# Two-layer trunk: Winograd-blocked feed-forward layers, token mixers and RMS norms

A Trainium2 kernel in Tile, and a series of changes to it. Each change is traced through the code, then its result is given.

The kernel keeps the residual in four SBUF tiles `xt` and runs, per layer, a feed-forward block, a set of mixers and a second feed-forward block. Each feed-forward block uses a seven-product two-by-two block scheme in `up` and `down`, with operands split into F32R high and low parts and three matmuls for each pair of split operands. A `Norm` object squares halves of `xt` on the Scalar engine, forms the inverse root, scales on Vector into one of two `xn` slots, and transposes on the tensor engine through PSUM into the next operand tiles. The tensor and Pool engines follow code order from `pd` on, and `down` and the opening section also fix the Vector and Activation order. Semaphores and slot waits come from the framework's tracking of every access to a tile.

## The inputs

The reference program's inputs, by name, type and shape:

~~~text
x: float32 [1, 512, 1024]
ffn1_norm: float32 [2, 1024]
ffn1_w1: float32 [2, 1024, 2816]
ffn1_w3: float32 [2, 1024, 2816]
ffn1_w2: float32 [2, 2816, 1024]
mix_norm: float32 [2, 1024]
w_in: float32 [2, 1024, 2048]
conf_conv_w: float32 [2, 31, 256]
conf_conv_b: float32 [2, 256]
conf_ln_g: float32 [2, 256]
conf_ln_b: float32 [2, 256]
sconv_w: float32 [2, 3, 256]
pool_w: float32 [2, 4, 64, 64]
pool_scale: float32 [2, 256]
gmlp_ln_g: float32 [2, 256]
gmlp_ln_b: float32 [2, 256]
gmlp_w_s: float32 [2, 4, 128, 128]
gmlp_b_s: float32 [2, 4, 128]
w_out: float32 [2, 1024, 1024]
ffn2_norm: float32 [2, 1024]
ffn2_w1: float32 [2, 1024, 2816]
ffn2_w3: float32 [2, 1024, 2816]
ffn2_w2: float32 [2, 2816, 1024]
final_norm: float32 [1024]
~~~

## The kernel

This version passes the check below.

~~~python
from contextlib import ExitStack
import numpy as np
import concourse.bass as bass
import concourse.tile as tile
from concourse import mybir
from concourse._compat import with_exitstack
from concourse.masks import make_identity
F32 = mybir.dt.float32
F32R = mybir.dt.float32r
AF = mybir.ActivationFunctionType
ALU = mybir.AluOpType
P = 128
T = 512
D = 1024
KD = D // P
DFF = 2816
KF = DFF // P
KH = KF // 2
DEPTH = 2
EPS = 1e-6
TAPS = 31
NB = T // P
WARM = 24
SUB = [(0, 2), (2, 2), (4, 2), (6, 2), (8, 2), (10, 1)]
MIX_ORDER = (4, 5, 2, 3, 6, 7)
C_CW = 0
C_CB = C_CW + 2 * TAPS
C_CG = C_CB + 2
C_CBB = C_CG + 2
C_SW = C_CBB + 2
C_PS = C_SW + 6
C_LAYER = C_PS + 2
C_IW = DEPTH * C_LAYER
C_R16 = C_IW + 2
C_ALL = C_R16 + 32
@with_exitstack
def trunk(ctx: ExitStack, tc: tile.TileContext, x, par, gains, tab, w13, w2, wi, wg, wo, out):
    nc = tc.nc
    V, S, G, PE = nc.vector, nc.scalar, nc.gpsimd, nc.tensor
    const = ctx.enter_context(tc.tile_pool(name="const", bufs=1))
    acts = ctx.enter_context(tc.tile_pool(name="acts", bufs=1))
    wts = ctx.enter_context(tc.tile_pool(name="wts", bufs=3))
    tmp = ctx.enter_context(tc.tile_pool(name="tmp", bufs=2))
    small = ctx.enter_context(tc.tile_pool(name="small", bufs=2))
    psm = ctx.enter_context(tc.tile_pool(name="psm", bufs=8, space=bass.MemoryType.PSUM))
    mean_w = const.tile([P, P], F32, name="mean_w")
    V.memset(mean_w, 1.0 / 256.0)
    ones = const.tile([P, 4], F32, name="ones")
    V.memset(ones, 1.0)
    expo = const.tile([P, 4], F32, name="expo")
    V.memset(expo, -0.5)
    warm = const.tile([P, 4], F32, name="warm")
    S.activation(warm, ones, AF.Silu)
    xt = [acts.tile([P, D], F32, name=f"x{b}", tag=f"x{b}") for b in range(NB)]
    def load_gain(i):
        g = tmp.tile([P, D], F32, tag="gain", name=f"gain{i}", bufs=1)
        nc.sync.dma_start(g, gains[i])
        return g
    for b in (2, 3):
        nc.sync.dma_start(xt[b], x[b])
    first_gain = load_gain(0)
    ident = const.tile([P, P], F32, name="ident")
    make_identity(nc, ident)
    def bank(name, shape=(P, T)):
        return psm.tile(list(shape), F32, tag="ps", name=name)
    def load(src, shape, name):
        raw = wts.tile(list(shape), F32, tag="raw", name=f"raw_{name}", bufs=6)
        nc.sync.dma_start(raw, src)
        return raw
    def split_w(raw, shape, name, pool=None, tags=("whi", "wlo")):
        pool = pool or wts
        hi = pool.tile(list(shape), F32R, tag=tags[0], name=f"whi_{name}")
        S.copy(hi, raw)
        lo = pool.tile(list(shape), F32R, tag=tags[1], name=f"wlo_{name}")
        V.tensor_tensor(lo, raw, hi.bitcast(F32), ALU.subtract)
        return hi, lo
    def load_w(src, ncol, name):
        return split_w(load(src, (P, ncol), name), (P, ncol), name)
    def mm3(ps, sh, sl, mh, ml, first, last, more=False):
        PE.matmul(ps, sh, mh, start=first, stop=False, skip_group_check=more)
        PE.matmul(ps, sh, ml, start=False, stop=False, skip_group_check=more)
        PE.matmul(ps, sl, mh, start=False, stop=last, skip_group_check=more)
    def rsqrt(v, n, name):
        y = small.tile([P, n], F32, tag=f"ry{n}", name=f"ry_{name}", bufs=4)
        G.tensor_tensor(y, v, expo[:, 0:n], ALU.pow)
        return y
    class Norm:
        def __init__(self, name, index):
            self.name, self.index = name, index
            self.quarters = index % 3 != 1
            self.ss, self.y, self.xn = {}, {}, {}
            self.gain = None
            self.op = {}
            self.t = {}
        def square(self, b, c):
            with tc.high_priority(offset=400):
                if b not in self.ss:
                    self.ss[b] = small.tile([P, 2], F32, tag="ss", name=f"ss_{self.name}{b}", bufs=4)
                sq = tmp.tile([P, T], F32, tag="sq", name=f"sq_{self.name}{b}{c}", bufs=1)
                S.activation(
                    sq, xt[b][:, c * T : (c + 1) * T], AF.Square, scale=1.0 / 32.0,
                    accum_out=self.ss[b][:, c : c + 1],
                )
        def root(self, b):
            with tc.high_priority(offset=400):
                if self.gain is None:
                    self.gain = first_gain if self.index == 0 else load_gain(self.index)
                v = small.tile([P, 1], F32, tag="nv", name=f"nv_{self.name}{b}", bufs=4)
                ss = self.ss[b]
                G.tensor_scalar(v, ss[:, 0:1], ss[:, 1:2], EPS, ALU.add, ALU.add)
                self.y[b] = rsqrt(v, 1, f"{self.name}{b}")
        def scale(self, b):
            if b not in self.y:
                self.root(b)
            with tc.high_priority(offset=400):
                xn = tmp.tile([P, D], F32, tag="xn", name=f"xn_{self.name}{b}")
                V.scalar_tensor_tensor(xn, xt[b], self.y[b], self.gain, ALU.mult, ALU.mult)
                self.xn[b] = xn
        def turned(self, b, q):
            ps = bank(f"pt_{self.name}{b}{q}", (P, 4, P))
            for k in range(4):
                c = (4 * q + k) * P
                PE.transpose(ps[:, k], self.xn[b][:, c : c + P], ident)
            return ps
        def operand(self, key, tag):
            t = acts.tile([P, 2, 4, 256], F32R, tag=tag, name=f"{key}_{self.name}")
            self.op[key] = t[:, 0], t[:, 1]
            return self.op[key]
        def sum_tile(self, key, j):
            self.t[key] = acts.tile([P, 4, 256], F32, tag=f"SU{j}", name=f"{key}f_{self.name}")
            return self.t[key]
        def turn(self, b):
            if not self.quarters:
                with tc.high_priority(offset=400):
                    if "h0" not in self.op:
                        for q in range(2):
                            for e, p in enumerate("hl"):
                                self.op[f"{p}{q}"] = acts.tile(
                                    [P, 4, T], F32R, tag=f"q{2 * q + e}", name=f"g{p}{q}_{self.name}"
                                )
                    s = slice(b * P, (b + 1) * P)
                    for q in range(2):
                        ps = self.turned(b, q)
                        hi, lo = self.op[f"h{q}"], self.op[f"l{q}"]
                        S.copy(hi[:, :, s], ps)
                        V.tensor_tensor(lo[:, :, s], ps, hi[:, :, s].bitcast(F32), ALU.subtract)
                return
            r = b // 2
            s = slice(b % 2 * P, (b % 2 + 1) * P)
            n = f"B{{}}{r + 1}"
            if n.format(1) not in self.op:
                if r == 1:
                    self.operand("B12", "q3")
                    self.operand("B22", "q2")
                    self.sum_tile("B12", 0)
                    self.sum_tile("B22", 1)
                else:
                    self.operand("B11", "q0")
                    self.operand("B21", "q4")
                    self.sum_tile("T4", 3)
            ps = []
            with tc.high_priority(offset=400):
                for q in range(2):
                    ps.append(self.turned(b, q))
                    hi, lo = self.op[n.format(q + 1)]
                    S.copy(hi[:, :, s], ps[q])
                    V.tensor_tensor(lo[:, :, s], ps[q], hi[:, :, s].bitcast(F32), ALU.subtract)
            t = self.t
            if r == 1:
                S.copy(t["B12"][:, :, s], ps[0])
                S.copy(t["B22"][:, :, s], ps[1])
            else:
                t1, t2, t4 = t["B12"][:, :, s], t["B22"][:, :, s], t["T4"][:, :, s]
                V.tensor_tensor(t1, ps[0], t1, ALU.subtract)
                V.scalar_tensor_tensor(t2, t1, -1.0, t2, ALU.mult, ALU.subtract)
                V.scalar_tensor_tensor(t4, t2, -1.0, ps[1], ALU.mult, ALU.subtract)
        def third(self):
            V.tensor_tensor(self.sum_tile("T3", 2), self.t["B22"], self.t["B12"], ALU.subtract)
            self.split("T3", "T3", "q6")
        def split(self, key, of, tag):
            hi, lo = self.operand(key, tag)
            S.copy(hi, self.t[of])
            V.tensor_tensor(lo, self.t[of], hi.bitcast(F32), ALU.subtract)
        def h(self, k):
            return self.op[f"h{k // 4}"][:, k % 4]
        def l(self, k):
            return self.op[f"l{k // 4}"][:, k % 4]
        def last(self, b):
            self.scale(b)
            nc.sync.dma_start(out[b], self.xn[b])
    HALF = (slice(0, 256), slice(256, 512))
    W = (P, 2, 4, P)
    def quarter_of(f, i, m, k, name):
        return load(w13[f, i, m, k], W, f"{name}{i}{m}{k}")
    def up(f, nrm, turns, name, raw=None):
        a = [
            [acts.tile([P, n, T], F32, tag=f"a{h}{j}", name=f"a{h}{j}_{name}") for j, (_, n) in enumerate(SUB)]
            for h in range(2)
        ]
        s1, s2 = {}, {}
        def sums(j):
            n = SUB[j][1]
            a11, a21 = a[0][j][:, :, HALF[0]], a[0][j][:, :, HALF[1]]
            a22 = a[1][j][:, :, HALF[1]]
            t = acts.tile([P, 2, n, 256], F32, tag=f"SU{j}", name=f"s_{name}{j}")
            s1[j], s2[j] = t[:, 0], t[:, 1]
            V.tensor_tensor(s1[j], a21, a22, ALU.subtract)
            V.tensor_tensor(s2[j], s1[j], a11, ALU.subtract)
            V.tensor_tensor(a21, a11, a21, ALU.subtract)
        i = KH - 1
        if raw is None:
            raw = {(m, k): quarter_of(f, i, m, k, name) for m in range(2) for k in range(2)}
        w = {}
        for n, (m, k) in enumerate(((0, 0), (0, 1), (1, 0), (1, 1))):
            hi = wts.tile(list(W), F32R, tag="whi" if n < 3 else "raw", name=f"whi_{name}{i}{m}{k}", bufs=3 if n < 3 else 6)
            S.copy(hi, raw[m, k])
            lo = wts.tile(list(W), F32R, tag="wlo" if n < 3 else "raw", name=f"wlo_{name}{i}{m}{k}", bufs=3 if n < 3 else 6)
            V.tensor_tensor(lo, raw[m, k], hi.bitcast(F32), ALU.subtract)
            w[m, k] = hi, lo
        ps = {(m, e): bank(f"p{2 * e + 1}_{name}{i}{m}") for m in range(2) for e in range(2)}
        nrm.third()
        for r in (1, 0):
            for m in range(2):
                for n, (x, y) in enumerate(((0, 0), (0, 1), (1, 0))):
                    if (r, m, n) == (1, 1, 1):
                        turns()
                    for e in range(2):
                        for k in range(KD):
                            PE.matmul(
                                ps[m, e][:, HALF[r]], w[m, k // 4][x][:, e, k % 4],
                                nrm.op[f"B{k // 4 + 1}{r + 1}"][y][:, k % 4],
                                start=n == 0 and k == 0, stop=n == 2 and k == KD - 1,
                            )
        for m in range(2):
            sg = tmp.tile([P, T], F32, tag="sg", name=f"sg_{name}{i}{m}", bufs=1)
            S.activation(sg, ps[m, 0], AF.Silu)
            V.tensor_tensor(a[m][-1][:, 0], ps[m, 1], sg, ALU.mult)
        sums(len(SUB) - 1)
        nrm.split("T2", "B22", "q1")
        nrm.split("T1", "B12", "q5")
        nrm.split("T4", "T4", "q3")
        def product(p, wv, key, first, last):
            hi, lo = wv
            g = nrm.op[key]
            for e in range(2):
                for k in range(4):
                    mm3(
                        p[:, e], hi[:, e, k], lo[:, e, k], g[0][:, k], g[1][:, k],
                        first and e == 0 and k == 0, last and k == 3, not first or e == 1,
                    )
        def gate(sg, p1, p3, to, sign):
            S.activation(sg, p1, AF.Silu, scale=sign)
            if sign > 0:
                V.tensor_tensor(to, p3, sg, ALU.mult)
            else:
                V.scalar_tensor_tensor(to, p3, sign, sg, ALU.mult, ALU.mult)
        for i in range(KH - 1):
            j, jj = i // 2, i % 2
            to = {(m, r): a[m][j][:, jj, HALF[r]] for m in range(2) for r in range(2)}
            nm = f"{name}{i}"
            def quarter(m, k, e):
                return load(w13[f, i, m, k], W, f"{nm}{e}")
            a11 = quarter(0, 0, "a")
            p1 = quarter(1, 0, "d")
            G.dma_start(p1, w13[f, i, 1, 1], accum_op=ALU.add)
            a12 = quarter(0, 1, "b")
            a21 = quarter(1, 0, "e")
            G.dma_start(a21, w13[f, i, 0, 0], accum_op=ALU.add)
            a22 = quarter(1, 1, "g")
            def sw(t, m):
                return split_w(t, W, f"{nm}{m}")
            X, Wb, Z = (bank(f"p{x}_{nm}", (P, 2, 256)) for x in "xwz")
            sn = tmp.tile([P, 2, 2, 256], F32, tag="xn", name=f"sn_{nm}")
            s5 = tmp.tile([P, 2, 256], F32, tag="sq", name=f"s5_{nm}", bufs=1)
            product(X, sw(a11, "a"), "B11", True, True)
            S.copy(sn[:, 0], X)
            product(Wb, sw(a12, "b"), "B21", True, True)
            V.tensor_tensor(a11, p1, a11, ALU.add)
            product(X, sw(a11, "c"), "T2", False, True)
            V.tensor_tensor(a12, a11, a12, ALU.add)
            S.copy(sn[:, 1], X)
            V.tensor_tensor(sn[:, 0], Wb, sn[:, 0], ALU.add)
            gate(sn[:, 0, 0], sn[:, 0, 0], sn[:, 0, 1], to[0, 0], 1.0)
            product(Z, sw(p1, "d"), "T1", True, True)
            S.copy(s5, Z)
            product(X, sw(a21, "e"), "T3", False, True)
            V.tensor_tensor(s5, X, s5, ALU.add)
            gate(s5[:, 0], s5[:, 0], s5[:, 1], to[1, 1], -1.0)
            product(Z, sw(a12, "f"), "B22", False, True)
            V.tensor_tensor(sn[:, 1], Z, sn[:, 1], ALU.add)
            gate(sn[:, 1, 0], sn[:, 1, 0], sn[:, 1, 1], to[0, 1], 1.0)
            product(X, sw(a22, "g"), "T4", False, True)
            sg = tmp.tile([P, 256], F32, tag="sg", name=f"sg_{nm}", bufs=1)
            gate(sg, X[:, 0], X[:, 1], to[1, 0], -1.0)
            if jj == 1:
                sums(j)
        return a, s1, s2
    def down(f, a, s1, s2, nxt, name, end=False):
        tt = [acts.tile([P, 4, T], F32, tag=f"q{q}", name=f"tt{q}_{name}") for q in range(3)]
        J = len(SUB)
        last = J - 1
        def tview(j):
            n = SUB[j][1]
            return tt[j // 2][:, (j % 2) * 2 : (j % 2) * 2 + n]
        def piece(r, c, j, m):
            k, n = SUB[j]
            return load(w2[f, r, c, :, k : k + n], (P, n, T), f"{name}{m}{j}")
        def add_on(j, r, c):
            k, n = SUB[j]
            G.dma_start(tview(j), w2[f, r, c, :, k : k + n], accum_op=ALU.add)
        def quarter(r, h, j):
            return a[h][j][:, :, HALF[r]]
        steps = []
        for one, two in ("ab", "de", "cf"):
            steps += [(one, 0), (one, 1)]
            for j in range(J - 2):
                steps += [(two, j), (one, j + 2)]
            steps += [(two, J - 2), (two, J - 1)]
        steps += [("g", j) for j in range(J)]
        raws, av, wv, asplits = {}, {}, {}, []
        def fetch(s):
            if s >= len(steps):
                return
            m, j = steps[s]
            where = {"a": (0, 0), "b": (0, 1), "c": (0, 1), "e": (1, 0), "g": (1, 1)}
            if m in where:
                raws[m, j] = piece(*where[m], j, m)
            if m == "c":
                raws["h", j] = piece(1, 1, j, "h")
        def presum(s):
            if s >= len(steps):
                return
            m, j = steps[s]
            if m == "b":
                V.tensor_tensor(tview(j), raws["a", j], raws["b", j], ALU.add)
            elif m == "c":
                V.tensor_tensor(raws["c", j], raws["c", j], raws["h", j], ALU.add)
            elif m == "f":
                V.tensor_tensor(s2[j], s2[j], quarter(0, 1, j), ALU.add)
        def prepare(s):
            if s >= len(steps):
                return
            m, j = steps[s]
            n = SUB[j][1]
            src = {
                "a": lambda: quarter(0, 0, j), "b": lambda: s1[j], "c": lambda: quarter(1, 0, j),
                "d": lambda: s2[j], "e": lambda: quarter(0, 1, j), "f": lambda: quarter(1, 1, j),
                "g": lambda: s2[j],
            }[m]()
            if s % 2 == 0:
                asplits.append(
                    acts.tile([P, 2, 2, 2 * 256], F32R, tag=f"q{4 + s // 2 % 3}", name=f"as_{name}{m}{j}")
                )
            t = asplits[-1]
            hi, lo = (t[:, s % 2, x, : n * 256].rearrange("p (n t) -> p n t", n=n) for x in range(2))
            raw = tview(j) if m in "bdf" else raws[m, j]
            if s % 4 == 3:
                w = acts.tile([P, 2, n, T], F32R, tag="q3", name=f"w_{name}{m}{j}")
                whi, wlo = w[:, 0], w[:, 1]
            else:
                whi = wts.tile([P, n, T], F32R, tag="whi", name=f"whi_{name}{m}{j}")
                wlo = wts.tile([P, n, T], F32R, tag="wlo", name=f"wlo_{name}{m}{j}")
            S.copy(whi, raw)
            S.copy(hi, src)
            V.tensor_tensor(wlo, raw, whi.bitcast(F32), ALU.subtract)
            V.tensor_tensor(lo, src, hi.bitcast(F32), ALU.subtract)
            av[s], wv[s] = (hi, lo), (whi, wlo)
            if m == "b":
                add_on(j, 1, 1)
            elif m == "d":
                add_on(j, 1, 0)
        banks = {}
        def product(s, tiles=(0, 1)):
            m, j = steps[s]
            x = {"a": "x", "d": "x", "c": "x", "b": "z", "g": "z", "e": "w", "f": "r"}[m]
            if x not in banks:
                banks[x] = [bank(f"p{x}{t}_{name}") for t in range(2)]
            n = SUB[j][1]
            more = m in "dcg"
            for t in tiles:
                ts = slice(t * P, (t + 1) * P)
                for i in range(n):
                    mm3(
                        banks[x][t], av[s][0][:, i, ts], av[s][1][:, i, ts], wv[s][0][:, i], wv[s][1][:, i],
                        not more and j == 0 and i == 0, j == last and i == n - 1, more,
                    )
        def add(r, c, t, x, sign):
            b = 2 * r + t
            xs = xt[b][:, c * T : (c + 1) * T]
            V.scalar_tensor_tensor(xs, banks[x][t], 0.5 * sign, xs, ALU.mult, ALU.add)
        def joins(s):
            m, j = steps[s]
            if (m, j) == ("a", last):
                for t in range(2):
                    add(0, 0, t, "x", 1)
            elif (m, j) == ("d", 0):
                for t in range(2):
                    add(1, 1, t, "z", 1)
            elif (m, j) == ("d", last):
                for t in range(2):
                    add(0, 1, t, "x", -1)
            elif (m, j) == ("c", 2):
                for t in range(2):
                    add(0, 0, t, "w", 1)
            elif (m, j) == ("c", 3):
                for t in range(2):
                    nxt.square(t, 0)
            elif (m, j) == ("c", last):
                for t in range(2):
                    add(1, 1, t, "x", -1)
                for t in range(2):
                    add(1, 0, t, "x", 1)
            elif (m, j) == ("f", last - 1):
                for t in range(2):
                    nxt.square(2 + t, 1)
            elif (m, j) == ("f", last):
                for t in range(2):
                    add(1, 0, t, "r", 1)
                for t in range(2):
                    nxt.square(2 + t, 0)
                    nxt.root(2 + t)
            elif (m, j) == ("g", 0):
                for t in range(2):
                    if end:
                        nxt.last(2 + t)
                    else:
                        nxt.scale(2 + t)
        with tc.manual_schedule(engines={mybir.EngineType.DVE, mybir.EngineType.Activation}):
            for s in range(7):
                fetch(s)
            for s in range(2, 5):
                presum(s)
            for s in range(3):
                prepare(s)
            tail = len(steps) - 2
            for s in range(tail):
                fetch(s + 7)
                presum(s + 5)
                prepare(s + 3)
                product(s)
                joins(s)
            if not end:
                for t in range(2):
                    nxt.turn(2 + t)
            for t in range(2):
                for s in (tail, tail + 1):
                    product(s, (t,))
                add(0, 1, t, "z", 1)
                nxt.square(t, 1)
                nxt.root(t)
            for t in range(2):
                if end:
                    nxt.last(t)
                else:
                    nxt.scale(t)
    def ffn(f, nrm, nxt, name, turns, end=False, raw=None):
        down(f, *up(f, nrm, turns, name, raw), nxt, name, end)
    class Scratch:
        def __init__(self, nm):
            self.nm = nm
            self.free = {
                F32: [(f"SU{j}", 2) for j in range(5)] + [("SU5", 1), ("a05", 1), ("a15", 1)]
                + [(f"a{h}{j}", 2) for j in range(3) for h in range(2)],
                F32R: [("q4", 4), ("q5", 4), ("q6", 4), ("a03", 2), ("a13", 2)],
            }
            self.left = {F32: [], F32R: []}
        def __call__(self, name, dt=F32, shape=(P, T)):
            left = self.left[dt]
            if not left:
                tag, n = self.free[dt].pop(0)
                t = acts.tile([P, n, T], dt, tag=tag, name=f"scr_{name}")
                left.extend(t[:, i] for i in range(n))
            flat = left.pop(0)
            if len(shape) == 3:
                flat = flat.rearrange("p (a b) -> p a b", a=shape[1])
            return flat
    def mixers(l, nrm, nxt, turns):
        base = l * C_LAYER
        nm = f"L{l}"
        scratch = Scratch(nm)
        def col(c):
            return pt[:, c : c + 1]
        tg, tw, tp = (scratch(f"tab{i}_{nm}") for i in range(3))
        ws = scratch(f"ws_{nm}", shape=(P, 4, P))
        for i, t in enumerate((tg, tw, tp)):
            nc.sync.dma_start(t, tab[l, i])
        G.affine_select(
            ws, tw.rearrange("p (h t) -> p h t", t=P),
            pattern=[[0, 4], [1, P]], compare_op=ALU.is_ge, fill=0.0, base=0, channel_multiplier=-1,
        )
        def proj_w(mt):
            return load_w(wi[l, mt], D, f"{nm}i{mt}")
        def proj_mm(p, w, c=slice(0, T)):
            for k in range(KD):
                ks = slice(k * P, (k + 1) * P)
                mm3(p[:, c], w[0][:, ks], w[1][:, ks], nrm.h(k)[:, c], nrm.l(k)[:, c], k == 0, k == KD - 1)
        def proj(mt):
            w = proj_w(mt)
            p = bank(f"pi_{nm}{mt}")
            proj_mm(p, w)
            return p
        wgt = []
        for i, home in enumerate(((acts, ("a04", "a14")), (None, ("whi", "wlo")))):
            raw = load(wg[l, :, i * D : (i + 1) * D], (P, D), f"{nm}g{i}")
            wgt.append(split_w(raw, (P, D), f"{nm}g{i}", *home))
        vn = [None, None]
        def values(bp):
            pv = bank(f"pgv_{nm}{bp}", (P, 2, 256))
            for bb in range(2):
                b = 2 * bp + bb
                bs = slice(b * P, (b + 1) * P)
                for k in range(KD):
                    w = wgt[k // 4]
                    c = slice((k % 4) * 256, (k % 4 + 1) * 256)
                    mm3(pv[:, bb, :], nrm.h(k)[:, bs], nrm.l(k)[:, bs], w[0][:, c], w[1][:, c], k == 0, k == KD - 1)
            vt = scratch(f"gv_{nm}{bp}", shape=(P, 2, 256))
            st = small.tile([P, 2, 6], F32, tag="bst", name=f"bst_{nm}{bp}")
            mv = small.tile([P, 2, 2], F32, tag="bmv", name=f"bmv_{nm}{bp}")
            var = small.tile([P, 2], F32, tag="bva", name=f"bva_{nm}{bp}")
            for bb in range(2):
                V.bn_stats(st[:, bb], pv[:, bb])
                V.bn_aggr(mv[:, bb], st[:, bb])
            V.tensor_scalar_add(var, mv[:, :, 1], EPS)
            rs = rsqrt(var, 2, f"gl_{nm}{bp}")
            V.scalar_tensor_tensor(var, mv[:, :, 0], -1.0, rs, ALU.mult, ALU.mult)
            for bb in range(2):
                S.activation(
                    vt[:, bb], pv[:, bb], AF.Identity, bias=var[:, bb : bb + 1], scale=rs[:, bb : bb + 1]
                )
            V.tensor_tensor(vt, vt, tg[:, None, 0:256].broadcast_to([P, 2, 256]), ALU.mult)
            V.tensor_tensor(vt, vt, tg[:, None, 256:512].broadcast_to([P, 2, 256]), ALU.add)
            vn[bp] = vt
        ya = []
        def gated(j, pg, pv):
            g = scratch(f"cg_{nm}{j}")
            S.activation(g, pg, AF.Sigmoid)
            v = scratch(f"cv_{nm}{j}")
            V.tensor_tensor(v, pv, g, ALU.mult)
            ya.append((v, g))
        values(1)
        wgate, wval = proj_w(2), proj_w(0)
        pg, pv = bank(f"pi_{nm}2"), bank(f"pi_{nm}0")
        proj_mm(pg, wgate, HALF[1])
        turns()
        proj_mm(pv, wval, HALF[1])
        proj_mm(pg, wgate, HALF[0])
        proj_mm(pv, wval, HALF[0])
        gated(0, pg, pv)
        pg = proj(3)
        gated(1, pg, proj(1))
        values(0)
        mix = {}
        def pool(j):
            pp = proj(10 + j)
            xp = scratch(f"px_{nm}{j}")
            S.copy(xp, pp)
            bufs = [scratch(f"pw_{nm}{j}{i}") for i in range(2)]
            cur = xp
            for i, w in enumerate((1, 2) if j == 0 else (1, 2, 4, 8)):
                nx = bufs[i % 2]
                if i < (1 if j == 0 else 3):
                    S.copy(nx[:, 0:w], cur[:, 0:w])
                    V.tensor_tensor(nx[:, w:], cur[:, w:], cur[:, : T - w], ALU.add)
                else:
                    S.copy(nx[0:64], cur[0:64])
                    S.copy(nx[64:P, 0:w], cur[64:P, 0:w])
                    V.tensor_tensor(nx[64:P, w:], cur[64:P, w:], cur[64:P, : T - w], ALU.add)
                cur = nx
            d = bufs[0]
            n = slice(0, 16)
            V.tensor_tensor(d[:, n], cur[:, n], pt[:, C_R16 + 16 * j : C_R16 + 16 * j + 16], ALU.mult)
            V.tensor_tensor(d[:, n], d[:, n], xp[:, n], ALU.subtract)
            V.scalar_tensor_tensor(d[:, 16:], cur[:, 16:], col(C_IW + j), xp[:, 16:], ALU.mult, ALU.subtract)
            return d
        def pooled(j, d):
            py = bank(f"py_{nm}{j}")
            PE.matmul(py, tp[:, 256 + j * P : 256 + (j + 1) * P], d, start=True, stop=True)
            hi = scratch(f"yc_{nm}{j}h", F32R)
            S.activation(hi, py, AF.Copy, scale=col(base + C_PS + j))
            lo = scratch(f"yc_{nm}{j}l", F32R)
            V.scalar_tensor_tensor(lo, py, col(base + C_PS + j), hi.bitcast(F32), ALU.mult, ALU.subtract)
            mix[4 + j] = hi, lo
        def split2(t, name):
            hi = scratch(f"{name}h", F32R)
            S.copy(hi, t)
            lo = scratch(f"{name}l", F32R)
            V.tensor_tensor(lo, t, hi.bitcast(F32), ALU.subtract)
            return hi, lo
        def sconv(j, between):
            pc = proj(6 + j)
            c = scratch(f"sc_{nm}{j}")
            S.copy(c, pc)
            px = proj(8 + j)
            between()
            V.tensor_tensor(c, px, c, ALU.mult)
            acc = scratch(f"sa_{nm}{j}")
            for kk in range(3):
                cw = col(base + C_SW + j * 3 + 2 - kk)
                if kk == 0:
                    S.activation(acc, c, AF.Copy, scale=cw)
                else:
                    V.scalar_tensor_tensor(
                        acc[:, kk:], c[:, : T - kk], cw, acc[:, kk:], ALU.mult, ALU.add
                    )
            pb = proj(4 + j)
            V.tensor_tensor(acc, pb, acc, ALU.mult)
            mix[2 + j] = split2(acc, f"yb_{nm}{j}")
        def gating(j):
            pu = proj(12 + j)
            u = scratch(f"gu_{nm}{j}")
            S.copy(u, pu)
            pm = bank(f"pm_{nm}{j}")
            for b in range(NB):
                for hh in range(2):
                    h = 2 * j + hh
                    PE.matmul(
                        pm[hh * 64 : (hh + 1) * 64, b * P : (b + 1) * P],
                        vn[b // 2][:, b % 2, h * 64 : (h + 1) * 64],
                        ws[:, h, :],
                        start=True, stop=True,
                    )
            y = scratch(f"yd_{nm}{j}")
            V.tensor_tensor(
                y.rearrange("p (n t) -> p n t", t=P), pm.rearrange("p (n t) -> p n t", t=P),
                tp[:, None, j * P : (j + 1) * P].broadcast_to([P, NB, P]), ALU.add,
            )
            V.tensor_tensor(y, y, u, ALU.mult)
            mix[6 + j] = split2(y, f"yd_{nm}{j}")
        ds = [pool(j) for j in range(2)]
        for j in range(2):
            sconv(j, lambda: pooled(j, ds[j]))
        for j in range(2):
            gating(j)
        wr, pw = {}, {}
        def fetch(c):
            for i in range(3):
                src = wo[l, c, :, 2 * i : 2 * i + 2]
                raw = load(src, (P, 2, T), f"{nm}o{c}{i}")
                wr[c, i] = split_w(raw, (P, 2, T), f"{nm}o{c}{i}")
        def part(b, c, pieces=(0, 1, 2)):
            if (b, c) not in pw:
                pw[b, c] = bank(f"po_{nm}{b}{c}")
            bs = slice(b * P, (b + 1) * P)
            for i in pieces:
                for e in range(2):
                    hi, lo = mix[MIX_ORDER[2 * i + e]]
                    mm3(
                        pw[b, c], hi[:, bs], lo[:, bs], wr[c, i][0][:, e], wr[c, i][1][:, e],
                        i == 0 and e == 0, False,
                    )
        fetch(0)
        for kk in range(TAPS):
            for j in range(2):
                v, acc = ya[j]
                cw = col(base + C_CW + j * TAPS + TAPS - 1 - kk)
                if kk == 0:
                    S.activation(acc, v, AF.Identity, bias=col(base + C_CB + j), scale=cw)
                else:
                    V.scalar_tensor_tensor(acc[:, kk:], v[:, : T - kk], cw, acc[:, kk:], ALU.mult, ALU.add)
        part(2, 0, (0, 1))
        part(3, 0, (0, 1))
        part(2, 0, (2,))
        part(3, 0, (2,))
        pmn = bank(f"pmn_{nm}")
        for j in range(2):
            PE.matmul(pmn, mean_w, ya[j][1], start=(j == 0), stop=(j == 1))
        part(0, 0)
        part(1, 0)
        for j in range(2):
            V.tensor_tensor(ya[j][1], ya[j][1], pmn, ALU.subtract)
            S.activation(ya[j][0], ya[j][1], AF.Square)
        pst = bank(f"pst_{nm}")
        for b in range(NB):
            for j in range(2):
                PE.matmul(
                    pst[:, b : b + 1], ya[j][0][:, b * P : (b + 1) * P], ones[:, 0:1],
                    start=(j == 0), stop=(j == 1),
                )
        fetch(1)
        part(2, 1)
        v4 = small.tile([P, NB], F32, tag="rv4", name=f"rv_{nm}")
        V.tensor_scalar(v4, pst[:, 0:NB], 1.0 / 256.0, EPS, ALU.mult, ALU.add)
        rc = rsqrt(v4, NB, f"cl_{nm}")
        pr = bank(f"pr_{nm}")
        for b in range(NB):
            PE.transpose(pr[:, b * P : (b + 1) * P], rc[:, b : b + 1].broadcast_to([P, P]), ident)
        part(3, 1)
        for j in range(2):
            y, sg = ya[j][1], ya[j][0]
            g, b = col(base + C_CG + j), col(base + C_CBB + j)
            V.tensor_tensor(y, y, pr, ALU.mult)
            S.activation(sg, y, AF.Sigmoid, bias=b, scale=g)
            V.tensor_scalar(y, y, g, b, ALU.mult, ALU.add)
            V.tensor_tensor(y, y, sg, ALU.mult)
            mix[j] = split2(y, f"ya_{nm}{j}")
        wah, wal = (acts.tile([P, 2, 2, T], F32R, tag=f"q{e}", name=f"oa{'hl'[e]}_{nm}") for e in range(2))
        for c in range(2):
            raw = load(wo[l, c, :, 6:8], (P, 2, T), f"{nm}oa{c}")
            S.copy(wah[:, c], raw)
            V.tensor_tensor(wal[:, c], raw, wah[:, c].bitcast(F32), ALU.subtract)
        def ending(b, c):
            bs = slice(b * P, (b + 1) * P)
            for e in range(2):
                hi, lo = mix[e]
                mm3(pw[b, c], hi[:, bs], lo[:, bs], wah[:, c, e], wal[:, c, e], False, e == 1)
            with tc.high_priority(offset=400):
                xs = xt[b][:, c * T : (c + 1) * T]
                V.tensor_tensor(xs, pw[b, c], xs, ALU.add)
            nxt.square(b, c)
        part(0, 1)
        for b in (2, 3):
            ending(b, 0)
            ending(b, 1)
            nxt.scale(b)
        part(1, 1)
        for b in (0, 1):
            ending(b, 0)
            nxt.turn(2 + b)
            ending(b, 1)
            nxt.scale(b)
    ctx.enter_context(tc.manual_schedule(engines={mybir.EngineType.PE, mybir.EngineType.Pool}))
    pd = bank("pd")
    def warm_up(n):
        for _ in range(n):
            PE.matmul(pd[:, 0:P], mean_w, mean_w, start=True, stop=True)
    nrm = Norm("n0", 0)
    raw = {}
    with tc.manual_schedule(
        engines={mybir.EngineType.DVE, mybir.EngineType.Activation, mybir.EngineType.SP}
    ):
        for k in range(2):
            raw[0, k] = quarter_of(0, KH - 1, 0, k, "f0a")
        for b in (0, 1):
            nc.sync.dma_start(xt[b], x[b])
        for k in range(2):
            raw[1, k] = quarter_of(0, KH - 1, 1, k, "f0a")
        pt = const.tile([P, C_ALL], F32, name="pt")
        nc.sync.dma_start(pt, par)
        warm_up(WARM)
        for b in (2, 3):
            for c in range(2):
                nrm.square(b, c)
            nrm.scale(b)
        for b in (2, 3):
            nrm.turn(b)
            warm_up(3)
    for b in (0, 1):
        for c in range(2):
            nrm.square(b, c)
        nrm.scale(b)
    for l in range(DEPTH):
        def turns(nrm=nrm):
            for b in (0, 1):
                nrm.turn(b)
        nx = Norm(f"m{l}", 3 * l + 1)
        ffn(2 * l, nrm, nx, f"f{l}a", turns, raw=raw)
        raw = None
        nrm = nx
        def turns(nrm=nrm):
            for b in (0, 1):
                nrm.turn(b)
        nx = Norm(f"b{l}", 3 * l + 2)
        mixers(l, nrm, nx, turns)
        nrm = nx
        def turns(nrm=nrm):
            for b in (0, 1):
                nrm.turn(b)
        nx = Norm(f"a{l + 1}", 3 * l + 3)
        ffn(2 * l + 1, nrm, nx, f"f{l}b", turns, end=l + 1 == DEPTH)
        nrm = nx
def _lay_out(a):
    f = {k: np.asarray(v) for k, v in a.items()}
    L = DEPTH
    def cols(v):
        return v.reshape(-1, P).T
    par = np.zeros((P, C_ALL), np.float32)
    tab = np.zeros((L, 3, P, T), np.float32)
    for l in range(L):
        b = l * C_LAYER
        par[:, b + C_CW : b + C_CW + 2 * TAPS] = (
            f["conf_conv_w"][l].reshape(TAPS, 2, P).transpose(2, 1, 0).reshape(P, -1)
        )
        par[:, b + C_CB : b + C_CB + 2] = cols(f["conf_conv_b"][l])
        par[:, b + C_CG : b + C_CG + 2] = cols(f["conf_ln_g"][l])
        par[:, b + C_CBB : b + C_CBB + 2] = cols(f["conf_ln_b"][l])
        par[:, b + C_SW : b + C_SW + 6] = (
            f["sconv_w"][l].reshape(3, 2, P).transpose(2, 1, 0).reshape(P, -1)
        )
        par[:, b + C_PS : b + C_PS + 2] = cols(f["pool_scale"][l])
        tab[l, 0, :, 0:256] = f["gmlp_ln_g"][l][None]
        tab[l, 0, :, 256:512] = f["gmlp_ln_b"][l][None]
        tab[l, 2, :, 0:256] = (
            np.repeat(f["gmlp_b_s"][l], 64, axis=0).reshape(2, P, P).transpose(1, 0, 2).reshape(P, -1)
        )
        tab[l, 1] = f["gmlp_w_s"][l].transpose(2, 0, 1).reshape(P, -1)
        pw = tab[l, 2, :, 256:512].reshape(P, 2, P)
        for g in range(4):
            r = slice((g % 2) * 64, (g % 2) * 64 + 64)
            pw[r, g // 2, r] = f["pool_w"][l, g]
    for j, (wa, wb) in enumerate(((2, 4), (8, 16))):
        for r, w in ((slice(0, 64), wa), (slice(64, P), wb)):
            par[r, C_IW + j] = 1.0 / w
            par[r, C_R16 + 16 * j : C_R16 + 16 * j + 16] = 1.0 / np.minimum(np.arange(1, 17), w)
    def up(w):
        return w.reshape(2, 4, P, 2, KH, P).transpose(4, 3, 0, 2, 1, 5)
    def tiles(w, m):
        k = w.shape[0] // P
        return w.reshape(k, P, m, P).transpose(2, 1, 0, 3).reshape(m, P, k * P)
    norms, w13, w2 = [], [], []
    for l in range(L):
        norms += [f["ffn1_norm"][l], f["mix_norm"][l], f["ffn2_norm"][l]]
        for n in ("ffn1", "ffn2"):
            w13.append(np.stack([up(f[f"{n}_w1"][l]), up(f[f"{n}_w3"][l])], axis=4))
            w2.append(f[f"{n}_w2"][l].reshape(2, KH, P, 2, T).transpose(0, 3, 2, 1, 4))
    norms.append(f["final_norm"])
    gains = np.stack([np.broadcast_to(v, (P, D)) for v in norms])
    wi = np.stack([tiles(f["w_in"][l][:, : 14 * P], 14) for l in range(L)])
    wg = np.stack(
        [f["w_in"][l][:, 14 * P :].reshape(KD, P, 256).transpose(1, 0, 2).reshape(P, -1) for l in range(L)]
    )
    wt = np.stack([f["w_out"][l].reshape(KD, P, 2, T).transpose(2, 1, 0, 3) for l in range(L)])
    wo = wt[:, :, :, list(MIX_ORDER) + [0, 1]]
    c = np.ascontiguousarray
    return {
        "x": c(f["x"].reshape(NB, P, D)), "par": par, "gains": c(gains), "tab": tab,
        "w13": c(np.stack(w13)), "w2": c(np.stack(w2)), "wi": c(wi), "wg": c(wg), "wo": c(wo),
    }
def kernel(**inputs):
    import concourse.bacc as bacc
    from concourse.bass_utils import run_bass_kernel_spmd
    arrays = _lay_out(inputs)
    nc = bacc.Bacc("TRN2", target_bir_lowering=False, num_devices=1)
    args = [
        nc.dram_tensor(n, a.shape, mybir.dt.from_np(a.dtype), kind="ExternalInput").ap()
        for n, a in arrays.items()
    ]
    args.append(nc.dram_tensor("out", (NB, P, D), F32, kind="ExternalOutput").ap())
    with tile.TileContext(nc) as tc:
        trunk(tc, *args)
    r = run_bass_kernel_spmd(nc, [arrays], core_ids=[0])
    return np.ascontiguousarray(r.results[0]["out"].reshape(1, T, D))
~~~

## The check

Each version is built for the chip and then run in the instruction-level simulator with its race detector on. The run must end, and the outputs must be finite and agree with the reference within bounds. A version can fail by a data race (a PSUM bank conflict among them), a semaphore race, a deadlock, NaN or inf, wrong values, a read of memory that it has not written, or a refusal by the build. The simulator fills memory that was never written with NaN and refuses most reads of bytes that still belong to an earlier tile. Tile gives a tile its slot at its first write; tiles of one tag take their slots in the order in which the code first writes them, while other ready work may be reordered; a deadlock over slots is found when the kernel is built.

## Change 1, to the kernel above

~~~diff
--- before.py
+++ after.py
@@ -107,7 +107,7 @@
                     self.gain = first_gain if self.index == 0 else load_gain(self.index)
                 v = small.tile([P, 1], F32, tag="nv", name=f"nv_{self.name}{b}", bufs=4)
                 ss = self.ss[b]
-                G.tensor_scalar(v, ss[:, 0:1], ss[:, 1:2], EPS, ALU.add, ALU.add)
+                V.tensor_scalar(v, ss[:, 0:1], ss[:, 1:2], EPS, ALU.add, ALU.add)
                 self.y[b] = rsqrt(v, 1, f"{self.name}{b}")
         def scale(self, b):
             if b not in self.y:
~~~

The add of the two `ss` columns and `EPS` in `Norm.root` moves from the Pool engine to the Vector engine, while the power stays on Pool. Two things are to be checked: whether the manually ordered DVE stream in `down` reaches each add without a circular wait on `square`, and whether `rsqrt` on Pool reads `v` only after the Vector write.

Inside `down`, DVE and Activation follow code order. At `("f", last)` DVE has both `add(1, 0, t, "r", 1)` first and then the two `V.tensor_scalar` adds, while Activation has `square(2, 0)` and `square(3, 0)`. Column 1 was squared one step earlier, at `("f", last - 1)`. In the tail each `t` runs products, `add(0, 1, t, "z", 1)`, `square(t, 1)` and `root(t)`.

Each Vector add waits on a square, and that square waits on an `xt` update that stands earlier in the DVE stream. The operands of steps 40 and 41 are split at s = 37 and 38, behind the roots of blocks 2 and 3, but those roots wait only on squares whose `xt` updates need products up to step 35. In the tail the tensor engine needs nothing that stands behind the roots of blocks 0 and 1. Every wait points backwards, so no circle closes.

`v` is written on Vector and read by `G.tensor_tensor(y, v, expo[:, 0:n], ALU.pow)`. That is a tracked read after write across two engines, so Pool's read carries a wait on the Vector instruction. Tag `nv` has four slots and a `Norm` writes four `v` tiles, so a fifth write waits only for a power traced earlier.

Verdict: it passes the check.

Result: the version passed the check.

## Change 2, on top of change 1

~~~diff
--- before.py
+++ after.py
@@ -418,8 +418,10 @@
                     add(1, 0, t, "r", 1)
                 for t in range(2):
                     nxt.square(2 + t, 0)
+            elif (m, j) == ("g", 0):
+                for t in range(2):
                     nxt.root(2 + t)
-            elif (m, j) == ("g", 0):
+            elif (m, j) == ("g", 1):
                 for t in range(2):
                     if end:
                         nxt.last(2 + t)
@@ -447,7 +449,8 @@
                     product(s, (t,))
                 add(0, 1, t, "z", 1)
                 nxt.square(t, 1)
-                nxt.root(t)
+                if t == 0:
+                    nxt.root(t)
             for t in range(2):
                 if end:
                     nxt.last(t)
@@ -637,11 +640,10 @@
                 src = wo[l, c, :, 2 * i : 2 * i + 2]
                 raw = load(src, (P, 2, T), f"{nm}o{c}{i}")
                 wr[c, i] = split_w(raw, (P, 2, T), f"{nm}o{c}{i}")
-        def part(b, c, pieces=(0, 1, 2)):
-            if (b, c) not in pw:
-                pw[b, c] = bank(f"po_{nm}{b}{c}")
+        def part(b, c):
+            pw[b, c] = bank(f"po_{nm}{b}{c}")
             bs = slice(b * P, (b + 1) * P)
-            for i in pieces:
+            for i in range(3):
                 for e in range(2):
                     hi, lo = mix[MIX_ORDER[2 * i + e]]
                     mm3(
@@ -657,10 +659,8 @@
                     S.activation(acc, v, AF.Identity, bias=col(base + C_CB + j), scale=cw)
                 else:
                     V.scalar_tensor_tensor(acc[:, kk:], v[:, : T - kk], cw, acc[:, kk:], ALU.mult, ALU.add)
-        part(2, 0, (0, 1))
-        part(3, 0, (0, 1))
-        part(2, 0, (2,))
-        part(3, 0, (2,))
+        part(2, 0)
+        part(3, 0)
         pmn = bank(f"pmn_{nm}")
         for j in range(2):
             PE.matmul(pmn, mean_w, ya[j][1], start=(j == 0), stop=(j == 1))
~~~

In `down` the roots and scales of blocks 2 and 3 move one step later and block 1's explicit root goes; `part` loses its `pieces` argument and always runs three pieces. Two things are to be checked: whether every `scale` or `last` finds `y[b]` computed from both `ss` columns, and whether each `pw[b, c]` is opened once and accumulated whole before `ending`.

`steps` holds three groups of 12 and six `g` entries, 42 in all, and the loop covers indices 0 to 39. For blocks 2 and 3, `square(2 + t, 1)` stands at index 34, `square(2 + t, 0)` at 35, `root` at 36 and `scale` or `last` at 37, all ahead of `nxt.turn(2 + t)`. For blocks 0 and 1, `square(t, 0)` stands at `("c", 3)` and `square(t, 1)` in the tail. Block 0 is rooted there. Block 1 is rooted inside `scale` by `if b not in self.y`, after both its squares, and `last` starts with `self.scale(b)`.

`part` is called for eight distinct pairs, so each `pw[b, c]` gets one bank. A call issues 3 × 2 × 3 = 18 matmuls, with a start flag only on the first, and `ending` adds six with none. Each tile fills a whole 2 KiB bank; the Trainium skill, page "PSUM — Partial Sum Buffer", confines a first matmul's clearing to its own bank. `mix[2]` to `mix[7]` and the three `wr[0, i]` pairs precede `part(2, 0)`, and every `ending` follows its `part`.

Verdict: it passes the check.

Result: the version passed the check.

## Change 3, on top of change 1

~~~diff
--- before.py
+++ after.py
@@ -89,11 +89,13 @@
             self.name, self.index = name, index
             self.quarters = index % 3 != 1
             self.ss, self.y, self.xn = {}, {}, {}
+            self.order = {}
             self.gain = None
             self.op = {}
             self.t = {}
         def square(self, b, c):
             with tc.high_priority(offset=400):
+                self.order.setdefault(b, []).append(c)
                 if b not in self.ss:
                     self.ss[b] = small.tile([P, 2], F32, tag="ss", name=f"ss_{self.name}{b}", bufs=4)
                 sq = tmp.tile([P, T], F32, tag="sq", name=f"sq_{self.name}{b}{c}", bufs=1)
@@ -106,9 +108,10 @@
                 if self.gain is None:
                     self.gain = first_gain if self.index == 0 else load_gain(self.index)
                 v = small.tile([P, 1], F32, tag="nv", name=f"nv_{self.name}{b}", bufs=4)
-                ss = self.ss[b]
-                V.tensor_scalar(v, ss[:, 0:1], ss[:, 1:2], EPS, ALU.add, ALU.add)
-                self.y[b] = rsqrt(v, 1, f"{self.name}{b}")
+                c0, c1 = self.order[b]
+                G.tensor_scalar(v, self.ss[b][:, c0 : c0 + 1], EPS, None, ALU.add)
+                self.y[b] = small.tile([P, 1], F32, tag="ny", name=f"ny_{self.name}{b}", bufs=4)
+                G.tensor_scalar(self.y[b], self.ss[b][:, c1 : c1 + 1], v, -0.5, ALU.add, ALU.pow)
         def scale(self, b):
             if b not in self.y:
                 self.root(b)
@@ -418,8 +421,10 @@
                     add(1, 0, t, "r", 1)
                 for t in range(2):
                     nxt.square(2 + t, 0)
+            elif (m, j) == ("g", 0):
+                for t in range(2):
                     nxt.root(2 + t)
-            elif (m, j) == ("g", 0):
+            elif (m, j) == ("g", 1):
                 for t in range(2):
                     if end:
                         nxt.last(2 + t)
~~~

`root` now adds `EPS` to the first-squared column and forms `y` with one Pool add-and-power, using recorded column order; roots and scales of blocks 2 and 3 move one step later. Two things are to be checked: whether `order[b]` holds exactly two distinct columns at every `root`, and whether `G.tensor_scalar` with pointer `v` and immediate -0.5 yields the inverse root.

`square` appends `c` to `self.order[b]`, and `order` belongs to one `Norm`. In `trunk` the loop `for c in range(2)` gives [0, 1] before `nrm.scale(b)`. In `mixers`, `ending(b, 0)` and `ending(b, 1)` give [0, 1] before `nxt.scale(b)`. In `down`, blocks 2 and 3 get [1, 0] before `("g", 0)`, and blocks 0 and 1 get [0, 1]. The unpacking into `c0, c1` holds at every root.

The first new Pool line, on `G` = `nc.gpsimd`, uses `ALU.add` alone. The second, `G.tensor_scalar(self.y[b], self.ss[b][:, c1 : c1 + 1], v, -0.5, ALU.add, ALU.pow)`, asks for a power as second op. The algebra is right: column plus `v`, raised to -0.5. However, Pool's tensor-scalar form takes no power among its ops. `rsqrt` reaches the power on Pool through a different instruction, `tensor_tensor`, with the exponent in the tile `expo`.

The first `nrm.scale(b)`, with b = 2, calls `root` before the layer loop. The program is refused there, while it is being constructed.

Verdict: the build refuses it.

Result: the version was refused by the build.

~~~text
AssertionError: tensor_scalar on nc.gpsimd: op0=add and op1=pow must each be one of bypass, add, subtract, mult, max, min, is_equal, is_gt, is_ge, is_le, is_lt, the Pool engine's TENSOR_SCALAR op set (neuron-cc: NCC_IXCG966 "Instruction engine check failed (Pool)"; a bit-vector op pair is a Vector-engine-only form there, NCC_IBIR766). not_equal and the bit-vector ops run on nc.vector.tensor_scalar; divide, pow, mod and abs_max on neither engine's tensor_scalar
  line 844, in kernel: trunk(tc, *args)
  line 748, in trunk: nrm.scale(b)
  line 117, in scale: self.root(b)
  line 114, in root: G.tensor_scalar(self.y[b], self.ss[b][:, c1 : c1 + 1], v, -0.5, ALU.add, ALU.pow)
~~~

## Change 4, on top of change 1

~~~diff
--- before.py
+++ after.py
@@ -89,11 +89,13 @@
             self.name, self.index = name, index
             self.quarters = index % 3 != 1
             self.ss, self.y, self.xn = {}, {}, {}
+            self.order = {}
             self.gain = None
             self.op = {}
             self.t = {}
         def square(self, b, c):
             with tc.high_priority(offset=400):
+                self.order.setdefault(b, []).append(c)
                 if b not in self.ss:
                     self.ss[b] = small.tile([P, 2], F32, tag="ss", name=f"ss_{self.name}{b}", bufs=4)
                 sq = tmp.tile([P, T], F32, tag="sq", name=f"sq_{self.name}{b}{c}", bufs=1)
@@ -106,9 +108,10 @@
                 if self.gain is None:
                     self.gain = first_gain if self.index == 0 else load_gain(self.index)
                 v = small.tile([P, 1], F32, tag="nv", name=f"nv_{self.name}{b}", bufs=4)
-                ss = self.ss[b]
-                V.tensor_scalar(v, ss[:, 0:1], ss[:, 1:2], EPS, ALU.add, ALU.add)
-                self.y[b] = rsqrt(v, 1, f"{self.name}{b}")
+                c0, c1 = self.order[b]
+                G.tensor_scalar(v, self.ss[b][:, c0 : c0 + 1], EPS, None, ALU.add)
+                self.y[b] = small.tile([P, 1], F32, tag="ny", name=f"ny_{self.name}{b}", bufs=4)
+                G.scalar_tensor_tensor(self.y[b], self.ss[b][:, c1 : c1 + 1], v, expo[:, 0:1], ALU.add, ALU.pow)
         def scale(self, b):
             if b not in self.y:
                 self.root(b)
@@ -447,14 +450,15 @@
                     product(s, (t,))
                 add(0, 1, t, "z", 1)
                 nxt.square(t, 1)
-                nxt.root(t)
+                if t == 0:
+                    nxt.root(t)
             for t in range(2):
                 if end:
                     nxt.last(t)
                 else:
                     nxt.scale(t)
-    def ffn(f, nrm, nxt, name, turns, end=False, raw=None):
-        down(f, *up(f, nrm, turns, name, raw), nxt, name, end)
+    def ffn(f, nrm, nxt, name, turns, end=False):
+        down(f, *up(f, nrm, turns, name), nxt, name, end)
     class Scratch:
         def __init__(self, nm):
             self.nm = nm
~~~

`root` becomes two Pool instructions ordered by recorded column, block 1's explicit root in `down` is dropped, and `ffn` loses its `raw` parameter. Two things are to be checked: whether Pool accepts `G.scalar_tensor_tensor` with `ALU.add` and `ALU.pow` on these operands, and whether every call of `ffn` matches its signature and hands `up` the weights it needs.

`root` now ends with `G.scalar_tensor_tensor(self.y[b], self.ss[b][:, c1 : c1 + 1], v, expo[:, 0:1], ALU.add, ALU.pow)`, and `G` is `nc.gpsimd`. Its inputs are one column, the pointer scalar `v` and the exponent column, so the intended value is the inverse root of the full sum. Every `scalar_tensor_tensor` in the version it starts from stands on `V`. The form with a tensor, a pointer scalar and a second tensor runs only on the Vector engine, whatever its two ops. Pool cannot take this instruction.

`ffn` is now `def ffn(f, nrm, nxt, name, turns, end=False)`. The second call in the layer loop fits it. The first still reads `ffn(2 * l, nrm, nx, f"f{l}a", turns, raw=raw)` and passes a keyword that no longer exists, which is a second fault.

The order decides which one is met. The opening section runs `nrm.scale(b)` with b = 2, finds no `y[2]` and calls `root`, all before the layer loop. Construction stops at the Pool instruction, and the first `ffn` call is never reached.

Verdict: the build refuses it.

Result: the version was refused by the build.

~~~text
ValueError: I-143: Engine Pool is invalid for TensorScalarPtr instruction. Must be DVE. A scalar_tensor_tensor runs only on the Vector engine (DVE), and the compiler refuses the program. Use nc.vector.scalar_tensor_tensor
  line 843, in kernel: trunk(tc, *args)
  line 747, in trunk: nrm.scale(b)
  line 117, in scale: self.root(b)
  line 114, in root: G.scalar_tensor_tensor(self.y[b], self.ss[b][:, c1 : c1 + 1], v, expo[:, 0:1], ALU.add, ALU.pow)
~~~

## Change 5, on top of change 2

~~~diff
--- before.py
+++ after.py
@@ -748,6 +748,10 @@
         for c in range(2):
             nrm.square(b, c)
         nrm.scale(b)
+    pt = const.tile([P, C_ALL], F32, name="pt")
+    nc.sync.dma_start(pt, par)
+    for b in (2, 3):
+        nrm.turn(b)
     for l in range(DEPTH):
         def turns(nrm=nrm):
             for b in (0, 1):
~~~

Before the layer loop, `pt` is allocated and loaded a second time and `nrm.turn` runs again for blocks 2 and 3. Two things are to be checked: whether `xn[2]` and `xn[3]` can still be read when blocks 0 and 1 claim the two `xn` slots, and whether the second `pt` obtains a `const` slot and is loaded before its readers.

`scale(2)` and `scale(3)` fill the two `xn` slots, and `scale(0)` and `scale(1)` ask for them next. A slot is released after every accessor of its tile, and these now include the transposes of the second `turn`. Block 0 therefore waits for the second `turn(2)` on the tensor engine. Those transposes need only `xn[2]`, `ident` and a bank. Ahead of them come `pd` and four transpose banks, whose consumers all stand in the opening section. Nothing there waits on `scale(0)`, so no circle closes and `xn[2]` and `xn[3]` stay intact.

The repeat finds `"B12"` in `op`, allocates no operand or sum tile and writes the same values into `hi`, `lo` and `t`. The in-place update of `t["B12"]` in `turn(0)` and `turn(1)` comes later, inside `up`.

Both `pt` tiles share one tag in `const`, which has one slot, and each tile holds 186 × 4 = 744 bytes per partition. The first `pt` is accessed only by its load, so it is released when that lands. `mixers` reads the rebound `pt`, and each read waits on the second load.

Verdict: it passes the check.

Result: the version passed the check.

## Change 6, on top of change 1

~~~diff
--- before.py
+++ after.py
@@ -89,11 +89,13 @@
             self.name, self.index = name, index
             self.quarters = index % 3 != 1
             self.ss, self.y, self.xn = {}, {}, {}
+            self.order = {}
             self.gain = None
             self.op = {}
             self.t = {}
         def square(self, b, c):
             with tc.high_priority(offset=400):
+                self.order.setdefault(b, []).append(c)
                 if b not in self.ss:
                     self.ss[b] = small.tile([P, 2], F32, tag="ss", name=f"ss_{self.name}{b}", bufs=4)
                 sq = tmp.tile([P, T], F32, tag="sq", name=f"sq_{self.name}{b}{c}", bufs=1)
@@ -106,9 +108,10 @@
                 if self.gain is None:
                     self.gain = first_gain if self.index == 0 else load_gain(self.index)
                 v = small.tile([P, 1], F32, tag="nv", name=f"nv_{self.name}{b}", bufs=4)
-                ss = self.ss[b]
-                V.tensor_scalar(v, ss[:, 0:1], ss[:, 1:2], EPS, ALU.add, ALU.add)
-                self.y[b] = rsqrt(v, 1, f"{self.name}{b}")
+                c0, c1 = self.order[b]
+                G.tensor_scalar(v, self.ss[b][:, c0 : c0 + 1], EPS, None, ALU.add)
+                self.y[b] = small.tile([P, 1], F32, tag="ny", name=f"ny_{self.name}{b}", bufs=4)
+                G.scalar_tensor_tensor(self.y[b], self.ss[b][:, c1 : c1 + 1], v, expo[:, 0:1], ALU.add, ALU.pow)
         def scale(self, b):
             if b not in self.y:
                 self.root(b)
~~~

`root` now adds `EPS` to the first-squared column on Pool, then forms `y` with one Pool `scalar_tensor_tensor` that adds the other column and applies the power. Two things are to be checked: whether Pool accepts `G.scalar_tensor_tensor` with `ALU.add` and `ALU.pow` on these operands, and whether `order[b]` holds exactly two distinct columns whenever `root` unpacks it.

The new line is `G.scalar_tensor_tensor(self.y[b], self.ss[b][:, c1 : c1 + 1], v, expo[:, 0:1], ALU.add, ALU.pow)`, with `G` bound to `nc.gpsimd`. The Pool instruction before it, `G.tensor_scalar(v, self.ss[b][:, c0 : c0 + 1], EPS, None, ALU.add)`, is a plain add. The new one combines a tensor column, the per-partition scalar `v` and a second tensor from `expo`. Arithmetically it gives the sum of both columns and `EPS` to the power -0.5. The instruction form, though, is one that only the Vector engine executes, and neither the op pair nor the one-column shape alters that. Pool is no legal engine for it.

`order[b]` is sound. In the opening section `for c in range(2)` records [0, 1] before `nrm.scale(b)`, `mixers` records [0, 1], and `down` records [1, 0] for blocks 2 and 3 and [0, 1] for blocks 0 and 1.

The first root belongs to b = 2 in the opening section. The unpacking succeeds there, the add is accepted, and the program is refused at the next Pool instruction, before any layer is traced.

Verdict: the build refuses it.

Result: the version was refused by the build.

~~~text
ValueError: I-143: Engine Pool is invalid for TensorScalarPtr instruction. Must be DVE. A scalar_tensor_tensor runs only on the Vector engine (DVE), and the compiler refuses the program. Use nc.vector.scalar_tensor_tensor
  line 842, in kernel: trunk(tc, *args)
  line 746, in trunk: nrm.scale(b)
  line 117, in scale: self.root(b)
  line 114, in root: G.scalar_tensor_tensor(self.y[b], self.ss[b][:, c1 : c1 + 1], v, expo[:, 0:1], ALU.add, ALU.pow)
~~~
